# A change to a kernel

A Trainium2 kernel in raw Bass. Each change is traced through the code before it is run; then its result is given, and at the end why.

## The inputs

From the reference program:

~~~python
D_MODEL = 1024
BATCH = 1
SEQ = 1024
DEPTH = 1
CHUNK = 64
POOL_WIDTH = 512
POOL_WINDOWS = (2, 4, 8, 16)
POOL_GROUPS = len(POOL_WINDOWS)
POOL_GROUP_DIM = POOL_WIDTH // POOL_GROUPS
HEAD_DIM = 64
N_Q_HEADS = 8
N_KV_HEADS = 2
GQA_GROUP = N_Q_HEADS // N_KV_HEADS
WINDOW = 128
WINDOW_CHUNKS = WINDOW // CHUNK
ROPE_THETA = 500000.0
ROT_DIM = HEAD_DIM // 4
Q_WIDTH = N_Q_HEADS * HEAD_DIM
KV_WIDTH = N_KV_HEADS * HEAD_DIM
IN_WIDTH = POOL_WIDTH + Q_WIDTH + 2 * KV_WIDTH + 2 * D_MODEL
SPLITS = (POOL_WIDTH,
          POOL_WIDTH + Q_WIDTH,
          POOL_WIDTH + Q_WIDTH + KV_WIDTH,
          POOL_WIDTH + Q_WIDTH + 2 * KV_WIDTH,
          POOL_WIDTH + Q_WIDTH + 2 * KV_WIDTH + D_MODEL)
PEER_HEADS = 8
PEER_QDIM = 256
PEER_HALF = PEER_QDIM // 2
N_KEYS = 128
N_EXPERTS = N_KEYS * N_KEYS
PEER_TOPK = 16
PEER_BLOCK = 128
EPS = 1e-6
kernel_name = "chunk_causal_pool_swa_peer_hybrid"
_drawn_inputs = setup_inputs
def setup_inputs(seed: int = 0) -> dict:
    key = jax.random.key(seed)
    ks = jax.random.split(key, 17)
    f32 = jnp.float32
    n = lambda k, shape: jax.random.normal(k, shape, f32)
    return {
        "x": n(ks[0], (BATCH, SEQ, D_MODEL)),
        "g_mix": 1.0 + 0.02 * n(ks[1], (DEPTH, D_MODEL)),
        "w_in": n(ks[2], (DEPTH, D_MODEL, IN_WIDTH)) * D_MODEL ** -0.5,
        "w_pool_grp": n(ks[3], (DEPTH, POOL_GROUPS, POOL_GROUP_DIM, POOL_GROUP_DIM)) * POOL_GROUP_DIM ** -0.5,
        "pool_scale": 1.0 + 0.02 * n(ks[4], (DEPTH, POOL_WIDTH)),
        "attn_sinks": 0.5 * n(ks[5], (DEPTH, N_Q_HEADS)),
        "w_branch_pool": n(ks[6], (DEPTH, POOL_WIDTH, D_MODEL)) * POOL_WIDTH ** -0.5,
        "w_branch_attn": n(ks[7], (DEPTH, Q_WIDTH, D_MODEL)) * Q_WIDTH ** -0.5,
        "w_out": n(ks[8], (DEPTH, D_MODEL, D_MODEL)) * D_MODEL ** -0.5,
        "g_ffn": 1.0 + 0.02 * n(ks[9], (DEPTH, D_MODEL)),
        "w_peer_q": n(ks[10], (DEPTH, D_MODEL, PEER_HEADS * PEER_QDIM)) * D_MODEL ** -0.5,
        "peer_keys_1": n(ks[11], (DEPTH, N_KEYS, PEER_HALF)) * PEER_HALF ** -0.5,
        "peer_keys_2": n(ks[12], (DEPTH, N_KEYS, PEER_HALF)) * PEER_HALF ** -0.5,
        "expert_down": n(ks[13], (DEPTH, N_EXPERTS, D_MODEL)) * D_MODEL ** -0.5,
        "expert_up": n(ks[14], (DEPTH, N_EXPERTS, D_MODEL)) * PEER_HEADS ** -0.5,
        "g_final": 1.0 + 0.02 * n(ks[15], (D_MODEL,)),
    }
def setup_inputs(seed=0):
    import zlib
    import numpy as np
    out = dict(_drawn_inputs(seed))
    spreads = {}
    factors = {'g_mix': 2.83, 'pool_scale': 9.47, 'attn_sinks': 64.0, 'g_final': 23.536, 'g_ffn': 22.391}
    for name, (base, spread) in spreads.items():
        noise = np.random.default_rng([zlib.crc32(name.encode()), seed]).standard_normal(out[name].shape)
        drawn = base * np.exp(spread * noise) if base else spread * noise
        out[name] = __import__('jax').numpy.asarray(drawn.astype(out[name].dtype))
    for name, factor in factors.items():
        out[name] = (out[name] * factor).astype(out[name].dtype)
    return out
~~~

## The kernel

This version passes the check below. Parts that the changes do not touch are left out, as marked.

~~~python
from contextlib import ExitStack
import concourse.bass as bass
from concourse import mybir
import numpy as np
P = 128
D = 1024
KD = D // P
T = 1024
TG = 512
NG = T // TG
TT = TG // P
NBLK = T // P
POOL_W = 512
NPOOL = 4
PAD = 16
NH = 8
# ... lines 17 to 19 left out
PH = 8
NK = 128
TOPK = 16
NSEL = PH * TOPK
NEXP = NK * NK
EPS = 1e-6
STAGES = 2
# ... lines 27 to 32 stand in the diff
U32 = mybir.dt.uint32
I32 = mybir.dt.int32
ALU = mybir.AluOpType
ACT = mybir.ActivationFunctionType
AX = mybir.AxisListType
SLOT_P, SLOT_K, SLOT_V, SLOT_Q = 0, 4, 5, 6
SLOT_MERGE = 10
SLOT_OUT = SLOT_MERGE + 3 * KD
# ... lines 41 to 48 left out
V_GMIX, V_GFFN, V_PSCALE = 0, KD, 2 * KD
V_SINK = V_PSCALE + NPOOL
NVEC = V_SINK + NH
R_COS, R_SIN, R_CNT = 0, TG, 2 * TG
NROPE = R_CNT + NPOOL * PAD
def mixer_jobs():
    jobs = [("xT", k) for k in range(KD)]
    jobs += [("p", j) for j in range(NPOOL)] + [("k",), ("v",), ("rot", 0)]
# ... lines 57 to 60 left out
    jobs += [("grp", 0), ("rot", 4)] + [("grp", j) for j in range(1, NPOOL)]
    jobs += [("sc", 0, i) for i in range(4)]
    for t in range(TT):
        jobs += [("pT", t, i) for i in range(4)]
        if t + 1 < TT:
            jobs += [("sc", t + 1, i) for i in range(4)]
# ... lines 67 to 81 left out
SLOT_READER = ([("p", j) for j in range(NPOOL)] + [("k",), ("v",)] + [("q", j) for j in range(4)]
               + [(n, m) for m in range(KD) for n in ("gp", "ga", "ba")]
               + [("xo", TT - 1, 1)] * KD + [("pq", h, i) for h in range(PH) for i in range(2)])
def mixer(nc, io, scr):
    with ExitStack() as ctx:
        def sb(name, shape, dt=F32):
            return ctx.enter_context(nc.sbuf_tensor(name, shape, dt))
        def sem(name):
            return ctx.enter_context(nc.semaphore(name))
# ... lines 91 to 94 left out
        wgrp = sb("wgrp", [P, NPOOL, P])
        gffn = sb("gffn", [P, D])
        rope = sb("rope", [P, NROPE])
        ring = sb("ring", [P, RING, D])
        x = sb("x", [P, TT, D])
        h = sb("h", [P, TT, D])
        hT = sb("hT", [P, KD, TG])
        pT = sb("pT", [P, NPOOL, PAD + TG])
        sums = sb("sums", [P, 2, PAD + TG])
        pooled = sb("pooled", [P, NPOOL, TG])
        ypT = sb("ypT", [P, NPOOL, TG])
        raw = sb("raw", [P, 2, TG])
        rot = sb("rot", [P, 2, TG])
        qz = sb("qz", [P, NH, TG])
# ... lines 109 to 121 left out
        cmask = sb("cmask", [P, 2, TOPK * TOPK])
        ctop = sb("ctop", [P, TT, TOPK], U32)
        cij = sb("cij", [P, 2, TT, TOPK], U32)
        cijf = sb("cijf", [P, 2, TT, TOPK])
        sel = sb("sel", [P, 2, TT, NSEL])
        vals = sb("vals", [P, 2, TT, TOPK])
# ... lines 128 to 141 stand in the diff
        x_in = sem("x_in")
        rope_in = sem("rope_in")
        slot_in = [sem(f"slot_in{i}") for i in range(RING)]
        job_full = sem("job_full")
        ssq_ready = sem("ssq_ready")
        var_ready = sem("var_ready")
# ... lines 148 to 153 left out
        roped = sem("roped")
        v_ready = sem("v_ready")
        pooled_ready = sem("pooled_ready")
# ... lines 157 to 169 left out
        qd_ready = sem("qd_ready")
        ss_ready = sem("ss_ready")
        garg_ready = sem("garg_ready")
        gexp_ready = sem("gexp_ready")
        topk_done = sem("topk_done")
        hit_ready = sem("hit_ready")
# ... lines 176 to 182 stand in the diff
        act_ready = sem("m_act_ready")
        act_out = sem("m_act_out")
        carried = sem("carried")
        dve_own = sem("dve_own")
        pool_own = sem("pool_own")
        frees = {}
# ... lines 189 to 191 left out
        for j in range(NPOOL):
            frees["p", j] = (p_ready, j + 1, NPOOL)
            frees["grp", j] = (yp_ready, j + 1, NPOOL)
# ... lines 195 to 197 left out
        for i in range(5):
            frees["rot", i] = (roped, i + 1, 5)
        for t in range(TT):
            for i in range(4):
                frees["sc", t, i] = (exp_ready, 9 * t + 2 * i + 2, 9 * TT)
# ... lines 203 to 211 left out
        for hd in range(PH):
# ... lines 213 to 218 left out
        def wait_job(eng, g, *job):
            eng.wait_ge(job_full, (g + 1) * NJ + JOBS[job] + 1)
        block = ctx.enter_context(nc.Block())
        @block.sync
        def _(sp):
            for dst, src in ((const, io["const"]), (vecs, io["vecs"]), (keys, io["keys"]),
                             (wgrp, io["wgrp"]), (gffn, io["gffn"])):
                sp.dma_start(dst[:], src).then_inc(consts_in, 16)
            def load_group(g):
                sp.dma_start(x[:], io["x"][g].rearrange("t p d -> p t d")).then_inc(x_in, 16)
                sp.dma_start(rope[:], io["rope"][g]).then_inc(rope_in, 16)
            for g in range(NG):
                if g == 0:
                    load_group(0)
                for s in range(NSLOT):
                    before = [r for r in range(s % RING, NSLOT, RING) if r < s] or [
                        r - NSLOT for r in range(s % RING, NSLOT, RING)]
                    r = before[-1]
                    if g or r >= 0:
                        sp.wait_ge(job_full, (g + (1 if r >= 0 else 0)) * NJ + JOBS[SLOT_READER[r % NSLOT]] + 1)
                    sp.dma_start(ring[:, s % RING], io["slots"][s]).then_inc(slot_in[s % RING], 16)
                    if g and s == SLOT_OUT + KD - 1:
# ... lines 241 to 248 stand in the diff
                            sp.dma_start(scr["x2"][g * TT + t],
                                         x[:, t]).then_inc(x2_out, 16)
                    if s == SLOT_PQ + 9:
                        for t in range(TT):
                            sp.wait_ge(h2_ready, g * TT + t + 1)
                            sp.dma_start(scr["h2"][g * TT + t], x[:, t]).then_inc(h2_out, 16)
                        sp.wait_ge(hT_ready, g * 2 * KD + 2 * KD)
                        sp.dma_start(scr["h2T"][g], hT[:].rearrange("p k n -> p (k n)")).then_inc(h2T_out, 16)
                    if s == SLOT_PQ + 11 and g + 1 < NG:
                        sp.wait_ge(h2_out, 16 * (g + 1) * TT)
# ... lines 259 to 266 stand in the diff
            sp.wait_ge(h2T_out, 16 * NG)
        def slot_uses(q):
            return len(range(q, NSLOT, RING))
        @block.tensor
        def _(pe):
            pe.sem_inc(job_full, NJ)
            pe.wait_ge(consts_in, 16 * 5)
            for g in range(NG):
# ... lines 275 to 301 left out
                for j in range(NPOOL):
# ... lines 303 to 316 left out
                def group(j):
                    out = begin("grp", j)
                    pe.wait_ge(pooled_ready, g * NPOOL + j + 1)
# ... lines 320 to 327 left out
                for j in range(1, NPOOL):
                    group(j)
                def scores(t):
                    if t == 0:
                        pe.wait_ge(roped, g * 5 + 5)
# ... lines 333 to 337 left out
                    for i in range(4):
                        out = begin("sc", t, i)
                        nc.tensor.matmul(out[:, 0:2 * WK], const[:, C_ROWS:C_ROWS + P], mask, start=True, stop=False)
                        for e in range(2):
                            ins = nc.tensor.matmul(out[:, e * WK:(e + 1) * WK], qz[:, 2 * i + e, t * P:(t + 1) * P],
# ... lines 343 to 363 left out
                for m in range(KD):
                    s = SLOT_MERGE + 3 * m
# ... lines 366 to 368 left out
                    if m == 0:
                        pe.wait_ge(yp_ready, g * NPOOL + NPOOL)
# ... lines 371 to 402 left out
        def _(act):
            act.wait_ge(consts_in, 16 * 5)
            def norm(g, n):
# ... lines 406 to 411 left out
                    for t in range(TT):
                        ins = nc.scalar.activation(h[:, t], x[:, t], ACT.Square, accum_out=ssq[:, t:t + 1])
# ... lines 414 to 417 left out
                    for t in range(TT):
                        nc.scalar.activation(h[:, t], x[:, t], ACT.Copy, scale=rinv[:, t:t + 1]).then_inc(h_ready, 1)
            def norm_turned(g, n):
                    for k in range(KD):
# ... lines 422 to 427 left out
                        nc.scalar.activation(hT[:, k], bank(*job)[:], ACT.Copy, scale=gain).then_inc(hT_ready, 1)
            for g in range(NG):
# ... lines 430 to 435 left out
                for j in range(NPOOL):
                    wait_job(act, g, "p", j)
                    nc.scalar.activation(pT[:, j, PAD:], bank("p", j)[:], ACT.Copy).then_inc(p_ready, 1)
                def keep_raw(i, *job):
                    wait_job(act, g, *job)
                    if i >= 2:
                        act.wait_ge(roped, g * 5 + i - 1)
# ... lines 443 to 448 left out
                for j in range(NPOOL):
                    wait_job(act, g, "grp", j)
                    nc.scalar.activation(ypT[:, j], bank("grp", j)[:], ACT.Copy,
                                         scale=vecs[:, V_PSCALE + j:V_PSCALE + j + 1]).then_inc(yp_ready, 1)
                def expon(t):
# ... lines 454 to 457 left out
                    for hd in range(NH):
                        src = bank("sc", t, hd // 2)[:, hd % 2 * WK:(hd % 2 + 1) * WK]
                        nc.scalar.activation(pr[:, hd, CH:], src, ACT.Exp, bias=negm[:, hd:hd + 1], scale=HD ** -0.5,
                                             accum_out=rs[:, hd:hd + 1]).then_inc(exp_ready, 1)
# ... lines 462 to 464 left out
                    wait_job(act, g, "yaT", t)
                    nc.scalar.activation(yaT[:, :, t * P:(t + 1) * P],
                                         bank("yaT", t)[:].rearrange("p (j c) -> p j c", j=4), ACT.Copy).then_inc(yaT_ready, 1)
                for m in range(KD):
                    if m >= 2:
                        act.wait_ge(merged, g * KD + m - 1)
# ... lines 471 to 479 stand in the diff
                    n = 2 * hd + i
                    wait_job(act, g, "pq", hd, i)
                    if n >= 4:
                        wait_job(act, g, "ss", (n - 4) // 2, i)
                    nc.scalar.activation(qd[:, n % 4], bank("pq", hd, i)[:], ACT.Copy).then_inc(qd_ready, 1)
                def gate_exp(hd):
# ... lines 486 to 497 left out
                            act.wait_ge(garg_ready, g * PH + hd - 1)
                        nc.scalar.activation(s12[:, hd % 2, i].rearrange("p t c -> p (t c)"), bank("ss", hd, i)[:],
                                             ACT.Copy).then_inc(ss_ready, 1)
                    if 0 < hd < PH - 1:
                        gate_exp(hd - 1)
                if g + 1 < NG:
# ... lines 504 to 509 stand in the diff
            nc.gpsimd.memset(pr[:], 0.0)
            nc.gpsimd.memset(pT[:, :, 0:PAD], 0.0)
            nc.gpsimd.memset(kT[:, 0:CH], 0.0)
# ... lines 513 to 518 stand in the diff
                    ins.then_inc(pool_own, 1)
                    pool.wait_ge(pool_own, own[0])
                if g:
                    wait_job(pool, g - 1, "grp", NPOOL - 1)
                pool.wait_ge(rope_in, 16 * (g + 1))
                for j in range(NPOOL):
                    pool.wait_ge(p_ready, g * NPOOL + j + 1)
                    src, lo = pT[:, j], 0
                    for i in range(j + 1):
                        lo += 1 << i
                        dst = sums[:, i % 2]
                        link(nc.gpsimd.tensor_tensor(dst[:, lo:], src[:, lo:], src[:, lo - (1 << i):PAD + TG - (1 << i)], ALU.add))
                        src = dst
                    head = src[:, PAD:2 * PAD]
                    link(nc.gpsimd.tensor_tensor(head, head, rope[:, R_CNT + j * PAD:R_CNT + (j + 1) * PAD], ALU.mult))
                    link(nc.gpsimd.tensor_scalar(src[:, PAD:], src[:, PAD:], 1.0 / (2 << j), None, ALU.mult))
# ... lines 535 to 549 stand in the diff
                if g + 1 < NG:
                    wait_job(pool, g, "pv", TT - 1)
                    nc.gpsimd.tensor_copy(pT[:, :, 0:PAD], pT[:, :, TG:TG + PAD]).then_inc(carried, 1)
# ... lines 553 to 558 stand in the diff
                        hit = hits[i].rearrange("p (t k) j -> p t k j", t=TT)
                        link(nc.gpsimd.tensor_tensor(hit, hit, itopf[:, i].unsqueeze(2)
                                                     .to_broadcast([P, TT, TOPK, TOPK]), ALU.mult))
                        for n in (8, 4, 2, 1):
                            dst = hit[:, :, :, 0:n] if n > 1 else sel[:, i, :, cols].unsqueeze(3)
                            link(nc.gpsimd.tensor_tensor(dst, hit[:, :, :, 0:n], hit[:, :, :, n:2 * n], ALU.add))
                    scaled = hits[0].rearrange("p n j -> p (n j)")[:, 0:TT * TOPK].rearrange("p (t k) -> p t k", t=TT)
                    link(nc.gpsimd.tensor_scalar(scaled, sel[:, 0, :, cols], float(NK), None, ALU.mult))
                    link(nc.gpsimd.tensor_tensor(scaled, scaled, sel[:, 1, :, cols], ALU.add))
                    nc.gpsimd.tensor_copy(eidx[:, :, cols], scaled).then_inc(chosen, 1)
# ... lines 569 to 571 left out
                for name, src in (("sel1", sel[:, 0]), ("sel2", sel[:, 1]), ("eidx", eidx[:]), ("gate", gate[:])):
                    pool.dma_start(scr[name][of].rearrange("t p n -> p t n"), src).then_inc(choice_out, 16)
        @block.vector
        def _(dve):
            dve.wait_ge(consts_in, 16 * 5)
            own = [0]
            for g in range(NG):
# ... lines 579 to 587 left out
                def norm(g, n):
                    dve.wait_ge(ssq_ready, 2 * g + n + 1)
                    nc.vector.tensor_scalar(var, ssq, 1.0 / D, EPS, ALU.mult, ALU.add).then_inc(var_ready, 1)
                    dve.wait_ge(std_ready, 2 * g + n + 1)
                    link(nc.vector.reciprocal(rinv, std))
                    link(nc.vector.tensor_tensor(tmp, rinv, rinv, ALU.mult))
                    link(nc.vector.tensor_tensor(tmp, tmp, var, ALU.mult))
                    link(nc.vector.tensor_scalar(tmp, tmp, -0.5, 1.5, ALU.mult, ALU.add))
                    nc.vector.tensor_tensor(rinv, rinv, tmp, ALU.mult).then_inc(rinv_ready, 1)
                if g == 0:
# ... lines 598 to 609 stand in the diff
                if g:
                    dve.wait_ge(chosen, g * PH)
                    dve.wait_ge(carried, 3 * g)
                    wait_job(dve, g - 1, "sc", TT - 1, 3)
                else:
                    dve.wait_ge(zeroed, 1)
                for i in range(5):
                    dve.wait_ge(raw_ready, g * 5 + i + 1)
                    mark(nc.vector.tensor_tensor(rot[:, 0], raw[:, i % 2], rope[:, R_COS:R_COS + TG], ALU.mult))
                    wait_job(dve, g, "rot", i)
                    link(nc.vector.tensor_tensor(rot[:, 1], bank("rot", i)[:], rope[:, R_SIN:R_SIN + TG], ALU.mult))
                    if i == 0:
                        nc.vector.tensor_tensor(kT[:, CH:], rot[:, 0], rot[:, 1], ALU.add).then_inc(roped, 1)
                    else:
                        mark(nc.vector.tensor_tensor(qz[0:HD, i - 1], rot[0:HD, 0], rot[0:HD, 1], ALU.add))
                        nc.vector.tensor_tensor(qz[HD:P, i + 3], rot[HD:P, 0], rot[HD:P, 1], ALU.add).then_inc(roped, 1)
                    dve.wait_ge(roped, g * 5 + i + 1)
                    if i in (2, 3):
                        some_dots(4)
                sink = vecs[:, V_SINK:V_SINK + NH]
                def maxima(t):
                    for i in range(4):
                        wait_job(dve, g, "sc", t, i)
                        mark(nc.vector.tensor_reduce(mx[:, 2 * i:2 * i + 2],
                                                     bank("sc", t, i)[:, 0:2 * WK].rearrange("p (e c) -> p e c", e=2),
# ... lines 635 to 638 left out
                    link(nc.vector.scalar_tensor_tensor(out=mx, in0=mx, scalar=HD ** -0.5, in1=sink, op0=ALU.mult, op1=ALU.max))
                    mark(nc.vector.tensor_scalar(negm, mx, -1.0, None, ALU.mult))
                    nc.vector.tensor_tensor(sarg, sink, mx, ALU.subtract).then_inc(m_ready, 1)
                    dve.wait_ge(m_ready, g * TT + t + 1)
                for t in range(TT):
                    maxima(t)
                    some_dots(4)
# ... lines 646 to 650 left out
                    link(nc.vector.tensor_tensor(den, rs, es, ALU.add))
                    link(nc.vector.reciprocal(den, den))
                    wait_job(dve, g, "pv", t)
                    nc.vector.tensor_tensor(ya[:].rearrange("p (a c) -> p a c", a=NH),
                                            bank("pv", t)[:].rearrange("p (a c) -> p a c", a=NH),
                                            den.unsqueeze(2).to_broadcast([P, NH, HD]), ALU.mult).then_inc(ya_ready, 1)
                    some_dots(4)
                for m in range(KD):
                    for i, n in enumerate(("bp", "ba")):
                        wait_job(dve, g, n, m)
                        dve.wait_ge(sig_ready, g * 2 * KD + 2 * m + 1 + i)
                        mark(nc.vector.tensor_tensor(sg[:, m % 2, i], bank(n, m)[:], sg[:, m % 2, i], ALU.mult))
                    linked()
                    nc.vector.tensor_tensor(mT[:, m], sg[:, m % 2, 0], sg[:, m % 2, 1], ALU.add).then_inc(merged, 1)
                    some_dots(12 if m < KD - 1 else NSEL - dots_made[0])
                if g:
                    dve.wait_ge(x_in, 16 * (NG + 1))
                for t in range(TT):
                    for n in range(2):
# ... lines 670 to 678 stand in the diff
                            mark(op(scores, masked, values, places))
                            done[c] = own[0]
                    done = [0] * len(chains)
                    step(lambda s, m, v, p: nc.vector.max(v[:, 0:8], s), True)
                    step(lambda s, m, v, p: nc.vector.match_replace(m, v[:, 0:8], s, NEG_BIG), False)
                    step(lambda s, m, v, p: nc.vector.max(v[:, 8:16], m), False)
                    step(lambda s, m, v, p: nc.vector.max_index(p[:, 0:8], v[:, 0:8], s), True)
                    step(lambda s, m, v, p: nc.vector.max_index(p[:, 8:16], v[:, 8:16], m), False)
                    linked()
                iota = const[:, C_IOTA:C_IOTA + TOPK]
                dve.wait_ge(pooled_ready, (g + 1) * NPOOL)
                def norm_gates(hd):
                    dve.wait_ge(gexp_ready, g * PH + hd + 1)
                    cols = slice(hd * TOPK, (hd + 1) * TOPK)
                    link(nc.vector.tensor_reduce(gsm[:, 1], vals[:, hd % 2], AX.X, ALU.add))
                    link(nc.vector.reciprocal(gsm[:, 1], gsm[:, 1]))
                    nc.vector.tensor_tensor(gate[:, :, cols], vals[:, hd % 2], gsm[:, 1].unsqueeze(2).to_broadcast([P, TT, TOPK]),
                                            ALU.mult).then_inc(topk_done, 1)
# ... lines 697 to 699 left out
                for hd in range(PH):
# ... lines 701 to 703 left out
                    for ts in ((0, 1), (2, 3)):
                        top16([(s12[:, hd % 2, i, t], smask[:, 2 * (t % 2) + i], vtop[:, t % 2, i], itop[:, i, t])
                               for t in ts for i in range(2)])
                        for t in ts:
                            a, b = vtop[:, t % 2, 0], vtop[:, t % 2, 1]
                            mark(nc.vector.tensor_tensor(cand[:, t % 2], a.unsqueeze(2).to_broadcast([P, TOPK, TOPK]),
                                                         b.unsqueeze(1).to_broadcast([P, TOPK, TOPK]), ALU.add))
                        linked()
                        top16([(cand[:, t % 2].rearrange("p a b -> p (a b)"), cmask[:, t % 2], vals[:, hd % 2, t], ctop[:, t])
# ... lines 713 to 724 left out
                    dve.sem_inc(garg_ready, 1)
                    for i in range(2):
                        nc.vector.tensor_tensor(hits[i], cijf[:, i].rearrange("p t k -> p (t k)").unsqueeze(2)
                                                .to_broadcast([P, TT * TOPK, TOPK]),
                                                iota.unsqueeze(1).to_broadcast([P, TT * TOPK, TOPK]),
                                                ALU.is_equal).then_inc(hit_ready, 1)
# ... lines 731 to 736 stand in the diff
NTC = TG // TC
NB1 = NBLK // 2
# ... lines 739 to 745 stand in the diff
    with ExitStack() as ctx:
        def sb(name, shape, dt=F32):
            return ctx.enter_context(nc.sbuf_tensor(name, shape, dt))
        def sem(name):
            return ctx.enter_context(nc.semaphore(name))
        const = sb("t_const", [P, NCONST])
        rows = sb("t_rows", [P, 3, TT, NSEL])
# ... lines 753 to 756 left out
        h2 = sb("t_h2", [P, NB, D])
        idx_all, idx = sb("idx_all", [P, NB, NSEL], I32), sb("t_idx", [P, NB, TOPK], I32)
        down = sb("down", [P, RD, D])
        dots, act_all = sb("t_dots", [P, NB, TOPK]), sb("act_all", [P, NB, NSEL])
# ... lines 761 to 768 left out
        idx_in, h2_in = sem("t_idx_in"), sem("t_h2_in")
        idx_copied = sem("t_idx_copied")
        down_in = [sem(f"t_down_in{i}") for i in range(RD)]
        dot_done = sem("t_dot_done")
        gelu_done = sem("gelu_done")
        act_out = sem("t_act_out")
        pool_waits = sem("t_pool_waits")
        block = ctx.enter_context(nc.Block())
        iota = const[:, C_IOTA:C_IOTA + P]
        @block.sync
        def _(sp):
# ... lines 780 to 787 stand in the diff
                    sp.sem_inc(sp_waits, 1)
                    dst = scr["table"][:, :, bass.ds(2 * m + i, 1)].rearrange("q p a c -> p q (a c)")
                    sp.dma_start(dst, out[:, i].rearrange("p q e t -> p q (e t)")).then_inc(chunk_out[i], 16)
                for i in range(2):
# ... lines 792 to 798 stand in the diff
            pool.wait_ge(idx_in, 16)
            with pool.Fori(0, PH) as m:
                for i in range(NB):
                    pool.wait_ge(dot_done, NDOT * m + TOPK * (i + 1))
                    pool.sem_inc(pool_waits, 1)
                    nc.gpsimd.tensor_copy(idx[:, i], idx_all[:, i, bass.ds(m * TOPK, TOPK)]).then_inc(idx_copied, 1)
                    for k in range(TOPK):
                        n = i * TOPK + k
                        if k == 0:
                            pool.wait_ge(idx_copied, NB * m + i + 1)
                        if k % 4 == 0:
                            pool.wait_ge(dot_done, NDOT * m + n + 4 + NDOT - RD)
                            pool.sem_inc(pool_waits, 1)
                        nc.gpsimd.indirect_dma_start(down[:, n % RD], None, io["down"], bass.IndirectOffsetOnAxis(
                            idx[:, i, k:k + 1], 0)).then_inc(down_in[n % RD], 16)
        @block.tensor
        def _(pe):
            pe.sem_inc(quad_done, ROH)
            pe.wait_ge(rows_in, 64)
            for i in range(3):
                for t in range(TT):
                    ins = nc.tensor.transpose(tbank[i][:, t * P:(t + 1) * P], rows[:, i, t], const[:, C_IDENT:C_IDENT + P])
# ... lines 821 to 830 left out
        def _(act):
# ... lines 832 to 835 left out
            with act.Fori(0, NTC // 2) as m:
                for u in range(QUADS):
# ... lines 838 to 843 left out
                    for b in range(NB):
                        if u == (QUADS * (b + 1) - 1) // NB:
                            act.wait_ge(dot_done, NDOT * m + TOPK * (b + 1) + NDOT)
                            nc.scalar.activation(act_all[:, b, bass.ds(m * TOPK, TOPK)], dots[:, b],
                                                 ACT.Gelu_apprx_tanh).then_inc(gelu_done, 1)
        @block.vector
        def _(dve):
            for i in range(2):
                dve.sem_inc(chunk_free[i], 1)
            dve.sem_inc(dot_done, NDOT)
            dve.sem_inc(gelu_done, NB)
            dve.wait_ge(cols_ready, 3)
            dve.wait_ge(h2_in, 16)
            with dve.Fori(0, NTC // 2) as m:
                for u in range(QUADS):
                    dve.wait_ge(quad_done, QUADS * m + u + 1)
                    second = cols[:, 1, bass.ds(m * 2 * TC + 4 * u, 4)]
                    nc.vector.tensor_tensor(hot[:, u % ROH, 1], iota.unsqueeze(1).to_broadcast([P, 4, P]),
                                            second.unsqueeze(2).to_broadcast([P, 4, P]), ALU.is_equal).then_inc(hot_ready, 1)
                    for t in range(4):
                        tok = m * 2 * TC + 4 * u + t
                        first, gate = (cols[:, i, bass.ds(tok, 1)] for i in (0, 2))
                        ins = nc.vector.tensor_scalar(hot[:, u % ROH, 0, t], iota, first, gate, ALU.is_equal, ALU.mult)
                    ins.then_inc(hot_ready, 1)
                    for n in range(NDOT * u // QUADS, NDOT * (u + 1) // QUADS):
                        b, k = n // TOPK, n % TOPK
                        if k == 0:
                            dve.wait_ge(gelu_done, NB * m + b + 1)
                        dve.wait_ge(down_in[n % RD], 16 * (NDOT // RD * m + n // RD + 1))
                        row = down[:, n % RD]
                        nc.vector.tensor_tensor_reduce(out=row, in0=row, in1=h2[:, b], scale=1.0, scalar=0.0, op0=ALU.mult,
                                                       op1=ALU.add, accum_out=dots[:, b, k:k + 1]).then_inc(dot_done, 1)
RU = 8
CHUNK = 4
NSTEP = NB1 * PH
assert NSTEP == NQ
def experts(nc, io, scr):
    NPAIR = 2 * NSTEP
    with ExitStack() as ctx:
        def sb(name, shape, dt=F32):
            return ctx.enter_context(nc.sbuf_tensor(name, shape, dt))
        def sem(name):
            return ctx.enter_context(nc.semaphore(name))
        next_act, next_gate = sb("next_act", [P, NSEL]), sb("next_gate", [P, NSEL])
        next_idx, idx_up = sb("next_idx", [P, NSEL], I32), sb("idx_up", [P, NSEL], I32)
        wts = sb("wts", [P, NSEL])
        up = sb("up", [P, RU, D])
        acc, acc_out = sb("acc", [P, D]), sb("acc_out", [P, D])
        h2T_hi, h2T_lo = sb("h2T_hi", [P, KD, TG], F32R), sb("h2T_lo", [P, KD, TG], F32R)
        tdown = sb("tdown", [P, 2, D])
        tdown_hi, tdown_lo = sb("tdown_hi", [P, 2, D], F32R), sb("tdown_lo", [P, 2, D], F32R)
        tup = sb("tup", [P, 2, D])
        tup_hi, tup_lo = sb("tup_hi", [P, 2, 2, D], F32R), sb("tup_lo", [P, 2, 2, D], F32R)
# ... lines 897 to 899 left out
        y = sb("y", [P, TT, D])
        h2T = up[:, 0:KD * TG // D].rearrange("p a d -> p (a d)").rearrange("p (k n) -> p k n", k=KD)
        abank = [ctx.enter_context(nc.psum_tensor(f"abank{i}", [P, TG], F32)) for i in range(2)]
        ybank = [ctx.enter_context(nc.psum_tensor(f"ybank{i}", [P, 512], F32)) for i in range(4)]
        idx_in, act_in = sem("idx_in"), sem("act_in")
        idx_taken, wts_ready = sem("idx_taken"), sem("wts_ready")
        idx_copied = sem("idx_copied")
# ... lines 907 to 927 left out
        def blocks(eng, one):
            with eng.Fori(0, NB1 - 1) as b:
                one(b, False)
            one(NB1 - 1, True)
        def pairs(b, last):
            for h in range(PH):
                for r in range(2):
                    end = last and h == PH - 1
                    yield b * PH + h, h, r, 2 * (b * PH + h) + r, not (end and r), not end
        def at(dram, i):
            return dram[i] if isinstance(i, int) else dram[bass.ds(i, 1)].rearrange("a p n -> p (a n)")
        @block.sync
        def _(sp):
            def load_tdown(p, q):
                sp.dma_start(tdown[:, q], at(io["downT"], 2 * p + q)).then_inc(tdown_in[q], 16)
# ... lines 943 to 949 left out
            up_tiles = io["up"].rearrange("(e p) d -> e p d", p=P)
            table = scr["table"].rearrange("q p c n -> q p (c n)")
            sp.dma_start(h2T.rearrange("p k n -> p (k n)"), scr["h2T"][1]).then_inc(h2T_in, 16)
# ... lines 953 to 956 left out
            sp.dma_start(next_idx[:], scr["eidx"][0]).then_inc(idx_in, 16)
            load_gates(0, 0)
            sp.dma_start(next_act[:], scr["act"][0]).then_inc(act_in, 16)
            sp.dma_start(next_gate[:], scr["gate"][0]).then_inc(act_in, 16)
# ... lines 961 to 967 left out
            def one(b, last):
                for n, h, r, p, more, more2 in pairs(b, last):
# ... lines 970 to 976 left out
                    if h == 1 and r == 0 and not last:
                        hold(idx_taken, b + 1)
                        sp.dma_start(next_idx[:], at(scr["eidx"], b + 1)).then_inc(idx_in, 16)
                        hold(wts_ready, b + 1)
                        sp.dma_start(next_act[:], at(scr["act"], b + 1)).then_inc(act_in, 16)
                        sp.dma_start(next_gate[:], at(scr["gate"], b + 1)).then_inc(act_in, 16)
# ... lines 983 to 986 left out
                sp.dma_start(at(scr["y"], b), acc_out[:]).then_inc(acc_stored, 16)
# ... lines 988 to 991 left out
            for t in range(TT):
                sp.dma_start(scr["y"][NB1 + t], y[:, t]).then_inc(y_stored, 16)
            sp.wait_ge(y_stored, 16 * TT)
        @block.gpsimd
        def _(pool):
            def gather(dst, table, idx, h, k, arrived):
                nc.gpsimd.indirect_dma_start(dst, None, table, bass.IndirectOffsetOnAxis(
                    idx[:, h * TOPK + k:h * TOPK + k + 1], 0)).then_inc(arrived, 16)
# ... lines 1000 to 1015 left out
            pool.wait_ge(idx_in, 16)
            nc.gpsimd.tensor_copy(idx_up[:], next_idx[:]).then_inc(idx_copied, 1)
            pool.wait_ge(h2T_low, KD)
            def one(b, last):
                for n, h, r, p, more, more2 in pairs(b, last):
                    if r == 0:
                        free(idx_copied, n + 1)
                    for q in range(2):
                        c = r * TOPK // 2 + q * CHUNK
                        free(up_used, 16 * n + c + CHUNK)
                        for k in range(c, c + CHUNK):
                            gather(up[:, k % RU], io["up"], idx_up, h, k, up_in[k % RU])
# ... lines 1028 to 1034 left out
                    if h == 1 and not last:
                        pool.wait_ge(idx_in, 16 * (b + 2))
                    free(up_used, 16 * n + RU)
                    nc.gpsimd.tensor_copy(idx_up[:, cols], next_idx[:, cols]).then_inc(idx_copied, 1)
                    if h == 0:
                        pool.wait_ge(idx_copied, n + 2)
# ... lines 1041 to 1078 left out
        def _(act):
# ... lines 1080 to 1091 left out
            def expert_gelu(p, q, first=False):
                act.wait_ge(a_ready, 2 * p + q + 1)
                if not first:
                    act.wait_ge(w_ready, 2 * p + q - 1)
                nc.scalar.activation(gl[:, q], abank[q][:], ACT.Gelu_apprx_tanh).then_inc(gl_ready, 1)
# ... lines 1097 to 1129 left out
        def _(dve):
            dve.sem_inc(up_used, RU)
            dve.sem_inc(y_added, 4)
            def weigh(b):
                dve.wait_ge(act_in, 32 * (b + 1))
                nc.vector.tensor_tensor(wts[:], next_act[:], next_gate[:], ALU.mult).then_inc(wts_ready, 1)
            def add_row(n, b, h, k):
                dve.wait_ge(up_in[k % RU], 16 * (TOPK // RU * n + k // RU + 1))
                wt = wts[:, h * TOPK + k:h * TOPK + k + 1]
                if h == 0 and k == 0:
                    dve.wait_ge(wts_ready, b + 1)
                    dve.wait_ge(acc_copied, b + 1)
                    nc.vector.tensor_scalar(acc[:], up[:, k % RU], wt, None, ALU.mult).then_inc(up_used, 1)
                else:
                    dve.wait_ge(up_used, 16 * n + k + RU)
                    nc.vector.scalar_tensor_tensor(out=acc[:], in0=up[:, k % RU], scalar=wt, in1=acc[:],
                                                   op0=ALU.mult, op1=ALU.add).then_inc(up_used, 1)
            def by_chunk(ap):
                return ap.rearrange("p (c t) -> p c t", t=TC)
            def weights(p, n, par, r, q, first=False):
                if q == 0:
                    if r == 0:
                        dve.wait_ge(gates_in[par], 16 * n + 16)
                    if not first:
                        dve.wait_ge(y_ready, 2 * TT * p)
                    if not first:
                        dve.wait_ge(w_low, 2 * p)
                dve.wait_ge(gl_ready, 2 * p + q + 3)
                nc.vector.tensor_tensor(by_chunk(w[:, q]), by_chunk(gl[:, q]), gates[:, par, :, 2 * r + q],
                                        ALU.mult).then_inc(w_ready, 1)
# ... lines 1160 to 1162 left out
            def add_y(p, t):
                for i in range(2):
                    dve.wait_ge(y_ready, 2 * TT * (p + 1) + 2 * t + i + 1)
                    part = y[:, t, i * 512:(i + 1) * 512]
                    nc.vector.tensor_tensor(part, part, ybank[t % 2 * 2 + i][:], ALU.add).then_inc(y_added, 1)
# ... lines 1168 to 1196 left out
def last_norm(nc, io, scr):
    RB = 4
    with ExitStack() as ctx:
        def sb(name, shape, dt=F32):
            return ctx.enter_context(nc.sbuf_tensor(name, shape, dt))
        def sem(name):
            return ctx.enter_context(nc.semaphore(name))
        gfin = sb("gfin", [P, D])
        x, yv, sq = sb("l_x", [P, NBLK, D]), sb("l_y", [P, RB, D]), sb("l_sq", [P, D])
# ... lines 1206 to 1212 left out
        def _(sp):
            sp.dma_start(gfin[:], io["gfin"]).then_inc(gfin_in, 16)
            for b in range(NBLK):
                sp.dma_start(x[:, b], scr["x2"][b]).then_inc(xy_in[b], 16)
                if b >= RB:
                    sp.wait_ge(x3_ready, b - RB + 1)
                sp.dma_start(yv[:, b % RB], scr["y"][b]).then_inc(xy_in[b], 16)
            for b in range(NBLK):
                sp.wait_ge(out_ready, b + 1)
                sp.dma_start(io["out"][b], x[:, b]).then_inc(out_done, 16)
            sp.wait_ge(out_done, 16 * NBLK)
        @block.scalar
        def _(act):
            for b in range(NBLK):
# ... lines 1227 to 1229 left out
                nc.scalar.activation(sq[:], x[:, b], ACT.Square, accum_out=ssq[:, b:b + 1]).then_inc(ssq_ready, 1)
# ... lines 1231 to 1233 left out
        def _(dve):
# ... lines 1235 to 1239 left out
            for b in range(NBLK):
                dve.wait_ge(xy_in[b], 32)
                nc.vector.tensor_tensor(x[:, b], x[:, b], yv[:, b % RB], ALU.add).then_inc(x3_ready, 1)
            dve.wait_ge(ssq_ready, NBLK)
            nc.vector.tensor_scalar(var, ssq, 1.0 / D, EPS, ALU.mult, ALU.add).then_inc(var_ready, 1)
            dve.wait_ge(std_ready, 1)
            link(nc.vector.reciprocal(rinv, std))
            link(nc.vector.tensor_tensor(tmp, rinv, rinv, ALU.mult))
            link(nc.vector.tensor_tensor(tmp, tmp, var, ALU.mult))
            link(nc.vector.tensor_scalar(tmp, tmp, -0.5, 1.5, ALU.mult, ALU.add))
            link(nc.vector.tensor_tensor(rinv, rinv, tmp, ALU.mult))
            dve.wait_ge(gfin_in, 16)
            for b in range(NBLK):
                nc.vector.scalar_tensor_tensor(out=x[:, b], in0=x[:, b], scalar=rinv[:, b:b + 1], in1=gfin[:],
                                               op0=ALU.mult, op1=ALU.mult).then_inc(out_ready, 1)
def build(nc, io):
    scr = {n: nc.dram_tensor(f"all_{n}", shape, dt, kind="Internal").ap() for n, shape, dt in (
        ("x2", (NBLK, P, D), F32), ("h2", (NBLK, P, D), F32), ("h2T", (NG, P, KD * TG), F32), ("y", (NBLK, P, D), F32),
        ("act", (NB1, P, NSEL), F32),
        ("eidx", (NBLK, P, NSEL), I32), ("sel1", (NBLK, P, NSEL), F32), ("sel2", (NBLK, P, NSEL), F32),
        ("gate", (NBLK, P, NSEL), F32), ("table", (NQ, P, NTC, QT * TC), F32))}
    mixer(nc, io, scr)
    if STAGES > 1:
        gate_table(nc, io, scr)
        experts(nc, io, scr)
        last_norm(nc, io, scr)
def slots_of(w_in, w_branch_pool, w_branch_attn, w_out, w_peer_q):
# ... lines 1267 to 1269 left out
    pool, q, k, v, gp, ga = np.split(w_in, np.cumsum([POOL_W, NH * HD, P, P, D]), axis=1)
    q = q.reshape(D, 2, 4, HD).transpose(0, 2, 1, 3).reshape(D, NH * HD)
    branches = np.concatenate([columns(w_branch_pool), columns(w_branch_attn)], axis=2)
    merge = np.stack([columns(gp), columns(ga), branches], axis=1).reshape(3 * KD, P, D)
    return np.concatenate([columns(pool), columns(k), columns(v), columns(q), merge,
                           w_out.reshape(KD, P, D), columns(w_peer_q)])
def constants():
# ... lines 1277 to 1300 left out
    for j in range(NPOOL):
# ... lines 1302 to 1304 left out
def arrays_of(x, g_mix, w_in, w_pool_grp, pool_scale, attn_sinks, w_branch_pool, w_branch_attn, w_out, g_ffn,
              w_peer_q, peer_keys_1, peer_keys_2, expert_down, expert_up, g_final):
    c, r = constants()
    vecs = np.concatenate([g_mix[0].reshape(KD, P).T, g_ffn[0].reshape(KD, P).T, pool_scale[0].reshape(NPOOL, P).T,
                           np.broadcast_to(attn_sinks[0], (P, NH))], axis=1)
    return {
        "x": x.reshape(NG, TT, P, D), "const": c, "rope": r, "vecs": vecs,
# ... lines 1312 to 1314 left out
        "gffn": np.broadcast_to(g_ffn[0], (P, D)), "gfin": np.broadcast_to(g_final, (P, D)),
        "down": expert_down[0], "up": expert_up[0],
        "downT": expert_down[0].reshape(NK, NK, KD, P).transpose(0, 3, 2, 1).reshape(NK, P, D),
    }
def kernel(**inputs):
# ... lines 1320 to 1323 left out
    io = {n: nc.dram_tensor(f"in_{n}", a.shape, F32, kind="ExternalInput").ap() for n, a in arrays.items()}
    io["out"] = nc.dram_tensor("out", (NBLK, P, D), F32, kind="ExternalOutput").ap()
    build(nc, io)
    r = run_bass_kernel_spmd(nc, [{f"in_{n}": a for n, a in arrays.items()}], core_ids=[0])
    return r.results[0]["out"].reshape(1, T, D)
~~~

## The check

Each version is built for the chip and then run in the instruction-level simulator with its race detector on. The run must end, and the outputs must be finite and agree with the reference within bounds. A version can fail by a data race, a semaphore race, a deadlock, NaN or inf, wrong values, a read of memory that it has not written, or a refusal by the build. The simulator fills memory that was never written with NaN and refuses most reads of bytes that still belong to an earlier tile.

## Change 1, to the kernel above

~~~diff
--- before.py
+++ after.py
@@ -27,6 +27,8 @@
 NEG_BIG = -3.4028234e38
 NBANK = 8
 RING = 8
+NMIX = 2
+DOTS_XO = 32
 HOIST = 6
 F32 = mybir.dt.float32
 F32R = mybir.dt.float32r
@@ -128,14 +130,16 @@
         gsm = sb("gsm", [P, 2, TT])
         eidx = sb("eidx", [P, TT, NSEL], I32)
         gate = sb("gate", [P, TT, NSEL])
-        dots = sb("m_dots", [P, NSEL])
+        dots = sb("m_dots", [P, NMIX, NSEL])
+        idx = sb("m_idx", [P, NMIX, NSEL], I32)
         mT = h[:].rearrange("p t d -> p (t d)").rearrange("p (k n) -> p k n", k=KD)
         qd = ypT
         s12 = pooled[:].rearrange("p a n -> p (a n)").rearrange("p (h i t c) -> p h i t c", h=2, i=2, t=TT)
         hits = [a[:].rearrange("p a n -> p (a n)")[:, 0:TT * TOPK * TOPK].rearrange("p (n j) -> p n j", j=TOPK)
                 for a in (sums, rot)]
         ident = const[:, C_IDENT:C_IDENT + P]
-        down, first_h2 = x, gffn
+        rows_of = [x, qz[:].rearrange("p a n -> p (a n)").rearrange("p (t d) -> p t d", d=D)]
+        h2_of = [gffn[:], rope[:, 0:D]]
         ssq, var, std, rinv, tmp = (small[:, 4 * i:4 * i + 4] for i in range(5))
         mx, negm, sarg, es, rs, den = (small[:, 24 + 8 * i:32 + 8 * i] for i in range(6))
         consts_in = sem("consts_in")
@@ -176,7 +180,8 @@
         chosen = sem("chosen")
         choice_out = sem("choice_out")
         zeroed = sem("zeroed")
-        first_h2_in = sem("first_h2_in")
+        h2_in = [sem(f"m_h2_in{i}") for i in range(NMIX)]
+        idx_copied = sem("m_idx_copied")
         down_in = [sem(f"m_down_in{i}") for i in range(TT)]
         dot_done = sem("m_dot_done")
         gffn_in = sem("gffn_in")
@@ -241,8 +246,10 @@
                         sp.wait_ge(dot_done, NSEL)
                         sp.dma_start(x[:], io["x"][g].rearrange("t p d -> p t d")).then_inc(x_in, 16)
                         sp.dma_start(gffn[:], io["gffn"]).then_inc(gffn_in, 16)
-                        sp.wait_ge(act_ready, 1)
-                        sp.dma_start(scr["act"][0], dots[:]).then_inc(act_out, 16)
+                    if g and s == SLOT_MERGE:
+                        sp.wait_ge(pooled_ready, (g + 1) * NPOOL)
+                        sp.wait_ge(roped, (g + 1) * 5)
+                        sp.dma_start(h2_of[1], scr["h2"][1]).then_inc(h2_in[1], 16)
                     if s == SLOT_PQ + 5:
                         for t in range(TT):
                             sp.wait_ge(x2_ready, g * 2 * TT + 2 * t + 2)
@@ -259,8 +266,11 @@
                         sp.wait_ge(pooled_ready, (g + 1) * NPOOL)
                         sp.wait_ge(roped, (g + 1) * 5)
                         load_group(g + 1)
-                        sp.dma_start(first_h2[:], scr["h2"][0]).then_inc(first_h2_in, 16)
-            sp.wait_ge(act_out, 16)
+                        sp.dma_start(h2_of[0], scr["h2"][0]).then_inc(h2_in[0], 16)
+            for b in range(NMIX):
+                sp.wait_ge(act_ready, b + 1)
+                sp.dma_start(scr["act"][b], dots[:, b]).then_inc(act_out, 16)
+            sp.wait_ge(act_out, 16 * NMIX)
             sp.wait_ge(x2_out, 16 * NBLK)
             sp.wait_ge(h2_out, 16 * NBLK)
             sp.wait_ge(choice_out, 64 * NG)
@@ -471,9 +481,6 @@
                     for i, n in enumerate(("gp", "ga")):
                         wait_job(act, g, n, m)
                         nc.scalar.activation(sg[:, m % 2, i], bank(n, m)[:], ACT.Sigmoid).then_inc(sig_ready, 1)
-                if g:
-                    act.wait_ge(dot_done, NSEL)
-                    nc.scalar.activation(dots[:], dots[:], ACT.Gelu_apprx_tanh).then_inc(act_ready, 1)
                 norm(g, 1)
                 norm_turned(g, 1)
                 def keep_q(hd, i):
@@ -504,6 +511,10 @@
                     norm_turned(g + 1, 0)
                 gate_exp(PH - 2)
                 gate_exp(PH - 1)
+                if g:
+                    for b in range(NMIX):
+                        act.wait_ge(dot_done, (b + 1) * NSEL)
+                        nc.scalar.activation(dots[:, b], dots[:, b], ACT.Gelu_apprx_tanh).then_inc(act_ready, 1)
         @block.gpsimd
         def _(pool):
             nc.gpsimd.memset(qz[:], 0.0)
@@ -513,6 +524,13 @@
             nc.gpsimd.memset(v[:, 0], 0.0).then_inc(zeroed, 1)
             pool.wait_ge(consts_in, 16 * 5)
             own = [0]
+            def gather_rows(first, end):
+                for c in range(first, end):
+                    if c >= TT:
+                        pool.wait_ge(dot_done, c - TT + 1)
+                    b, k = divmod(c, NSEL)
+                    nc.gpsimd.indirect_dma_start(rows_of[b][:, c % TT], None, io["down"], bass.IndirectOffsetOnAxis(
+                        idx[:, b, k:k + 1], 0)).then_inc(down_in[c % TT], 16)
             for g in range(NG):
                 def link(ins):
                     own[0] += 1
@@ -535,15 +553,17 @@
                     nc.gpsimd.tensor_tensor(pooled[:, j], src[:, PAD:], pT[:, j, PAD:], ALU.subtract).then_inc(pooled_ready, 1)
                     pool.wait_ge(pooled_ready, g * NPOOL + j + 1)
                 if g:
+                    nc.gpsimd.tensor_copy(idx[:], eidx[:, 0:NMIX]).then_inc(idx_copied, 1)
+                    pool.wait_ge(idx_copied, 1)
                     pool.wait_ge(h_ready, g * 2 * TT + TT)
-                    for c in range(NSEL):
-                        if c >= TT:
-                            pool.wait_ge(dot_done, c - TT + 1)
-                        nc.gpsimd.indirect_dma_start(down[:, c % TT], None, io["down"], bass.IndirectOffsetOnAxis(
-                            eidx[:, 0, c:c + 1], 0)).then_inc(down_in[c % TT], 16)
+                    gather_rows(0, NSEL)
+                    wait_job(pool, g, "sc", TT - 1, 3)
+                    gather_rows(NSEL, NSEL + TT)
                 if g:
                     pool.wait_ge(gffn_in, 16)
                 for t in range(TT):
+                    if g:
+                        gather_rows(NSEL + TT + t * DOTS_XO // TT, NSEL + TT + (t + 1) * DOTS_XO // TT)
                     pool.wait_ge(h_ready, g * 2 * TT + TT + t + 1)
                     pool.wait_ge(x2_out, 16 * (g * TT + TT))
                     nc.gpsimd.tensor_tensor(x[:, t], h[:, t], gffn[:], ALU.mult).then_inc(h2_ready, 1)
@@ -553,6 +573,9 @@
                     nc.gpsimd.tensor_copy(kT[:, 0:CH], kT[:, TG:TG + CH]).then_inc(carried, 1)
                     nc.gpsimd.tensor_copy(v[:, 0], v[:, TT]).then_inc(carried, 1)
                 for hd in range(PH):
+                    if g:
+                        rows = NSEL - TT - DOTS_XO
+                        gather_rows(NSEL + TT + DOTS_XO + hd * rows // PH, NSEL + TT + DOTS_XO + (hd + 1) * rows // PH)
                     cols = slice(hd * TOPK, (hd + 1) * TOPK)
                     for i in range(2):
                         pool.wait_ge(hit_ready, g * 2 * PH + 2 * hd + i + 1)
@@ -598,12 +621,13 @@
                     norm(0, 0)
                 def some_dots(n):
                     for c in range(dots_made[0], dots_made[0] + n if g else 0):
+                        b, k = divmod(c, NSEL)
                         dve.wait_ge(down_in[c % TT], 16 * (c // TT + 1))
-                        if c == 0:
-                            dve.wait_ge(first_h2_in, 16)
-                        row = down[:, c % TT]
-                        nc.vector.tensor_tensor_reduce(out=row, in0=row, in1=first_h2[:], scale=1.0, scalar=0.0, op0=ALU.mult,
-                                                       op1=ALU.add, accum_out=dots[:, c:c + 1]).then_inc(dot_done, 1)
+                        if k == 0:
+                            dve.wait_ge(h2_in[b], 16)
+                        row = rows_of[b][:, c % TT]
+                        nc.vector.tensor_tensor_reduce(out=row, in0=row, in1=h2_of[b], scale=1.0, scalar=0.0, op0=ALU.mult,
+                                                       op1=ALU.add, accum_out=dots[:, b, k:k + 1]).then_inc(dot_done, 1)
                     dots_made[0] += n if g else 0
                 dots_made = [0]
                 dve.wait_ge(rope_in, 16 * (g + 1))
@@ -670,9 +694,13 @@
                         wait_job(dve, g, "xo", t, n)
                         part = x[:, t, n * 512:(n + 1) * 512]
                         nc.vector.tensor_tensor(part, part, bank("xo", t, n)[:], ALU.add).then_inc(x2_ready, 1)
+                        if t * 2 + n < 2 * TT - 1:
+                            some_dots(DOTS_XO // 8)
                 norm(g, 1)
-                def top16(chains):
+                def top16(chains, fill=True):
                     def step(op, first):
+                        if not first and fill and g:
+                            some_dots(min(1, NMIX * NSEL - dots_made[0]))
                         for c, (scores, masked, values, places) in enumerate(chains):
                             if not first:
                                 dve.wait_ge(dve_own, done[c])
@@ -731,6 +759,8 @@
                     if hd:
                         norm_gates(hd - 1)
                 norm_gates(PH - 1)
+                if g:
+                    some_dots(NMIX * NSEL - dots_made[0])
 NQ = NK // 4
 QT = 4
 TC = 32
@@ -739,7 +769,7 @@
 def gate_table(nc, io, scr):
     QUADS = 2 * TC // 4
     ROH = 4
-    NB = NB1 - 1
+    NB = NB1 - NMIX
     RD = 8
     NDOT = NB * TOPK
     assert NTC // 2 == PH
@@ -780,8 +810,8 @@
             sp.dma_start(const[:], io["const"]).then_inc(rows_in, 16)
             for i, name in enumerate(("sel1", "sel2", "gate")):
                 sp.dma_start(rows[:, i], scr[name][TT:2 * TT].rearrange("t p n -> p t n")).then_inc(rows_in, 16)
-            sp.dma_start(idx_all[:], scr["eidx"][1:NB1].rearrange("t p n -> p t n")).then_inc(idx_in, 16)
-            sp.dma_start(h2[:], scr["h2"][1:NB1].rearrange("t p n -> p t n")).then_inc(h2_in, 16)
+            sp.dma_start(idx_all[:], scr["eidx"][NMIX:NB1].rearrange("t p n -> p t n")).then_inc(idx_in, 16)
+            sp.dma_start(h2[:], scr["h2"][NMIX:NB1].rearrange("t p n -> p t n")).then_inc(h2_in, 16)
             with sp.Fori(0, NTC // 2) as m:
                 for i in range(2):
                     sp.wait_ge(quad_kept, QUADS * m + (i + 1) * QUADS // 2 + ROH)
@@ -792,7 +822,7 @@
                     sp.wait_ge(chunk_out[i], 16 * (m + 1))
                     sp.sem_inc(chunk_free[i], 1)
             sp.wait_ge(gelu_done, NB * PH + NB)
-            sp.dma_start(scr["act"][1:NB1].rearrange("t p n -> p t n"), act_all[:]).then_inc(act_out, 16)
+            sp.dma_start(scr["act"][NMIX:NB1].rearrange("t p n -> p t n"), act_all[:]).then_inc(act_out, 16)
             sp.wait_ge(act_out, 16)
         @block.gpsimd
         def _(pool):
~~~

### Trace

1. The diff, hunk by hunk.
 - Constants: NMIX=2, DOTS_XO=32.
 - Buffers: `dots` becomes [P,2,128] and `m_idx` is new. `rows_of` is x and a [P,4,1024] view of qz. `h2_of` is gffn and rope[:,0:1024].
 - Semaphores: `h2_in[2]` and `idx_copied` are new.
 - SP: the act store moves to the end, a load into rope is added at SLOT_MERGE, and `h2_of[0]` is loaded at SLOT_PQ+11.
 - ACT: the Gelu moves behind the last `gate_exp`.
 - Pool: `gather_rows` is used in four places: 0..127, then 128..131, then 8 per t, then slices per hd.
 - DVE: `some_dots` is indexed by block and called in the xo loop, in `top16` steps and at the end.
 - gate_table: NB becomes NB1-NMIX=2, with slices from NMIX.

2. Aliases. qz has 8*512=4096 elements, the same as 4*1024. rope holds 1024+64, and R_CNT=1024, so the count columns stay outside `h2_of[1]`. Is qz still read when row 128 lands? Pool runs `wait_job(pool, g, "sc", TT - 1, 3)`, the last score matmul reading qz. Only g=1 gathers, so the destroyed zeros are not needed again. The wait closes this.

3. rope overwrite. SP waits for pooled_ready 8 and roped 10 before loading scr["h2"][1]. The fifth rotation is g=1's last cos/sin read. scr["h2"][1] was stored in g=0, and `sp.wait_ge(h2_out, 16 * (g + 1) * TT)` stood at 64 then. Can SP block PE here? Slots 0..9 are already issued, and rot 4 needs only q3, slot 9. DVE's dots at i=2,3 need gathers 0..7, which Pool issues once h_ready reaches 12, the first norm of g=1. No cycle there.

4. Index copy. `idx` takes eidx[:, 0:2] before the g=1 choices overwrite eidx, and Pool waits for idx_copied 1 before the gathers. eidx was written by Pool with the same partition layout, so each core reads its own partitions. int32 values below 16384 survive an fp32 path.

5. Reuse of down_in. Gather c waits for dot_done c-3, so dot c-4 is done and its gather has arrived. For c=128 the wait is 125, meaning dot 124 is done, so down_in[0] has no increment outstanding. One transfer per semaphore is in flight, as the Trainium skill's DMA page requires where it says two DMAs sharing a semaphore can fill each other's count.

6. x and gffn reload. SP waits for dot_done 128 before both loads. All block 0 dots are made by the last merge: `some_dots(12 if m < KD - 1 else NSEL - dots_made[0])`. Pool's gathers 0..127 are consumed by then, so x is free. Pool then issues 128..131, the last of these waiting for dot_done 128, and waits for gffn_in 16. Both are reachable.

7. Do the xo-loop dots have their gathers? For each (t,n) except the last, DVE runs
 `some_dots(DOTS_XO // 8)`, that is 4 dots, seven times: 28 dots, numbers 128..155. Only then comes `norm(g, 1)`. Pool runs
 `gather_rows(NSEL + TT + t * DOTS_XO // TT, ...)` and then `pool.wait_ge(h_ready, g * 2 * TT + TT + t + 1)`.
 - At t=0: gathers 132..139, waiting for dot_done 129..136. Dots 128..135 come from the first two DVE calls, so these pass. Then Pool waits for h_ready 8+4+1=13.
 - At t=1, gathers 140..147 would follow, behind that wait.

8. What raises h_ready to 13? Each `norm` on ACT adds 4: g=0 gives 4 and 8, and g=1's first norm gives 12. The thirteenth is the first `nc.scalar.activation(h[:, t], x[:, t], ACT.Copy, scale=rinv[:, t:t + 1])` of norm(1,1). It reads rinv, which DVE writes at the end of its `norm(g, 1)`, with rinv_ready. ACT's waits there are among left-out lines, but that scale operand needs the new rinv, and the kernel before the change was race-free. No g=2 exists, so no hoisted norm supplies the count.

9. DVE by hand in the xo loop.
 - (0,0): dots 128..131, gathered.
 - (0,1): dots 132..135, gathered.
 - (1,0): dots 136..139, gathered at Pool's t=0.
 - (1,1): dot 140 waits for down_in[0] at 16*(140//4+1)=576. Gather 140 is at Pool's t=1, so down_in[0] holds 35*16=560, from c=0..136.
 
 DVE therefore stands at dot 140, with three further calls and `norm(g, 1)` behind it. Pool stands at h_ready 13.

10. Could something else break the circle? Question: does any other engine issue row gathers? `gather_rows` is called only on Pool. Does any other instruction raise down_in? None printed in mixer. Do PE or ACT release Pool earlier? ACT's first h of norm(1,1) needs the rinv DVE has not reached, since `norm` on DVE is a straight sequence behind the loop and engine queues issue in order. The cycle is Pool (h_ready 13) to ACT (rinv) to DVE (down_in[0] 576) to Pool (gather 140). It does not depend on timing.

11. Remaining places, briefly. The final Gelu waits for dot_done 128 and 256, and SP stores each block after act_ready b+1. gate_table's NB=2 gives NDOT=32, a multiple of RD=8, with act slices 2..3 matching NB1=4. The `top16` filler and `hd` slices lie past the stall and are never reached in g=1. Growth in SBUF is about 1.5 KiB per partition in mixer.

12. Weighing. The aliases, the index copy and the semaphore reuse close by named waits. The xo fill asks DVE for 28 dots before the norm, while Pool offers rows for only 12 of them before waiting on that norm's result. This stop is certain on every schedule and precedes any output, so the forecast is a run that never ends.

Verdict before the run: it deadlocks (chance of passing: 4 in 100).

### Result

The version deadlocked.

~~~text
DeadlockException: Deadlock detected!
simulate(): machine quiescent with 29 timeline(s) still parked — deadlock:
  core 0 I-2196: parked on SemWait { wait: SyncWait { sync_type: semaphore, id: 116, ant_name: Some("h_ready"), wait_mode: sem_ge_imm, wait_value: Some(16), wait_reg: None }, receive_overhead_ns: 12 }
  core 0 I-2953: parked on SemWait { wait: SyncWait { sync_type: semaphore, id: 131, ant_name: Some("x2_ready"), wait_mode: sem_ge_imm, wait_value: Some(16), wait_reg: None }, receive_overhead_ns: 8 }
[cut]
~~~

## Trying a fix

Step 10's cycle, counted in step 9. `h_ready` stays at 12, so the waiter for 16 cannot pass. `x2_ready` stays at 12 with DVE at dot 140; the waiter for 16 is likely ACT's second norm. Rows 128 to 159 must be gathered before the first `h_ready` wait of Pool's product loop.

~~~diff
--- before.py
+++ after.py
@@ -559,10 +559,8 @@
                     gather_rows(0, NSEL)
                     wait_job(pool, g, "sc", TT - 1, 3)
-                    gather_rows(NSEL, NSEL + TT)
+                    gather_rows(NSEL, NSEL + DOTS_XO)
                 if g:
                     pool.wait_ge(gffn_in, 16)
                 for t in range(TT):
-                    if g:
-                        gather_rows(NSEL + TT + t * DOTS_XO // TT, NSEL + TT + (t + 1) * DOTS_XO // TT)
                     pool.wait_ge(h_ready, g * 2 * TT + TT + t + 1)
                     pool.wait_ge(x2_out, 16 * (g * TT + TT))
@@ -575,6 +573,6 @@
                 for hd in range(PH):
                     if g:
-                        rows = NSEL - TT - DOTS_XO
-                        gather_rows(NSEL + TT + DOTS_XO + hd * rows // PH, NSEL + TT + DOTS_XO + (hd + 1) * rows // PH)
+                        rows = NSEL - DOTS_XO
+                        gather_rows(NSEL + DOTS_XO + hd * rows // PH, NSEL + DOTS_XO + (hd + 1) * rows // PH)
                     cols = slice(hd * TOPK, (hd + 1) * TOPK)
                     for i in range(2):
~~~

Gather 159 waits for `dot_done` 156, exactly the dots made before DVE's norm. Each head then gathers 12 rows, matching four `top16` calls with three filler dots each; head 0 waits at most for 168, and head 7 ends at row 255. Thus no slice waits for the next head's dots. Tile space is unchanged. The remaining risk is a race or a left-out wait behind the old stop, such as one on the new use of `qz`. Chance of passing: 82 in 100.

The patched version passed the check.

The patched version passed in the simulator, not on a chip; the patch cures the cycle. "must be gathered" is too wide: the seven calls use rows 128 to 155, and 156 to 159 are only ahead of need. Given up is the spreading of gathers through Pool's product loop; rows 160 to 163 now follow that loop. Matching 12 rows per head rests on left-out lines 713 to 724 holding no other fill, and no run tested that hunk alone.

## Why change 1 failed

A queue that issues in order may wait for another engine's result only after it has issued everything of its own on which that result depends, directly or through other engines. The rule comes from the code's own semaphores. Before the change Pool's product loop held no gathers, and all dots were made by the last merge, so DVE's second norm depended on no row behind that loop's `h_ready` waits. Its rows stood behind the wait for `h_ready` 12, which the first norm of g=1 satisfies.

A chip would hang too: the Trainium skill's hang page lists unsatisfiable waits as a cause (not run).

The trace in hindsight. The forecast of the deadlock was right, and steps 7 to 10 decided it; they hold when recounted. Step 8 rested on left-out ACT lines for the norm's waits. The result supports that reading, because `h_ready` did not reach 16. The patched version keeps the `qz` and `rope` aliases, the index copy and the final Gelu, so the simulator objected to none of them there. Nor did a second stop show in the `top16` filler, which step 11 had left aside as lying past the stall.

To carry over. When a change spreads producer and consumer work over two engines' loops, count for each trip what the consumer demands against what the producer has issued before its next wait, and see whether that wait can pass only once the consumer has gone beyond what has been issued.
